# A change to a kernel

A Trainium2 kernel in raw Bass. Each change is traced through the code before it is run; then its result is given, and at the end why.

## The inputs

From the reference program:

~~~python
D_MODEL = 1024
BATCH = 1
SEQ = 256
DEPTH = 2
GRID_W = 64
CTX_LEN = 256
FNET_GROUPS = 4
FNET_GROUP_DIM = 128
FNET_WIDTH = FNET_GROUPS * FNET_GROUP_DIM
NA_HEADS = 8
NA_HEAD_DIM = 64
NA_WIDTH = NA_HEADS * NA_HEAD_DIM
NA_KH = 8
NA_KW = 16
NA_SCALE = NA_HEAD_DIM ** -0.5
MLA_HEADS = 8
MLA_Q_LORA = 256
MLA_KV_LORA = 128
MLA_NOPE_DIM = 64
MLA_ROPE_DIM = 32
MLA_V_DIM = 64
MLA_WIDTH = MLA_HEADS * MLA_V_DIM
MLA_SCALE = (MLA_NOPE_DIM + MLA_ROPE_DIM) ** -0.5
ATTN_BLOCK = 128
ROPE_BASE = 10000.0
N_BRANCH = 3
BRANCH_DIM = 512
FFN_HIDDEN = -(-8 * D_MODEL // (3 * 256)) * 256
NORM_EPS = 1e-5
DEEPNORM_ALPHA = (2 * DEPTH) ** 0.25
DEEPNORM_BETA = (8 * DEPTH) ** -0.25
IN_SIZES = (FNET_WIDTH, NA_WIDTH, NA_WIDTH, NA_WIDTH, MLA_Q_LORA, MLA_KV_LORA, MLA_ROPE_DIM, N_BRANCH * D_MODEL)
IN_DIM = int(sum(IN_SIZES))
IN_OFFSETS = [int(v) for v in np.cumsum(IN_SIZES)[:-1]]
N_MIXERS = 2
N_LAYERS_A = (DEPTH + N_MIXERS - 1) // N_MIXERS
LRU_WIDTH = D_MODEL
def setup_inputs(seed=0):
    out = dict(first_inputs(seed))
    for name, value in second_inputs(seed + 1).items():
        if name != "x":
            out[name + "_2"] = value
    return out
def setup_inputs(seed=0):
    import zlib
    import numpy as np
    out = dict(_drawn_inputs(seed))
    spreads = {}
    factors = {'c_ctx': 3.597,
     'b_mod': 3.173,
     'mla_q_norm_g': 8.0,
     'mla_kv_norm_g': 8.0,
     'w_qr': 4.685,
     'na_rpb': 8.0,
     'norm_mix_g_2': 3.459,
     'lru_b_y_2': 8.0,
     'lru_b_in_2': 6.433,
     'lru_conv_b_2': 5.9,
     'lru_b_a_2': 8.0,
     'lru_b_x_2': 8.0,
     'lru_b_out_2': 22.759,
     'norm_ffn_g_2': 3.703,
     'pool_scale_2': 4.201}
    for name, (base, spread) in spreads.items():
        noise = np.random.default_rng([zlib.crc32(name.encode()), seed]).standard_normal(out[name].shape)
        drawn = base * np.exp(spread * noise) if base else spread * noise
        out[name] = jnp.asarray(drawn.astype(out[name].dtype))
    for name, factor in factors.items():
        out[name] = (out[name] * factor).astype(out[name].dtype)
    return out
~~~

## The kernel

This version passes the check below. Parts that the changes do not touch are left out, as marked.

~~~python
from contextlib import ExitStack
import numpy as np
import concourse.bass as bass
from concourse import mybir
F32 = mybir.dt.float32
F32R = mybir.dt.float32r
ALU = mybir.AluOpType
ACT = mybir.ActivationFunctionType
AX = mybir.AxisListType
P = 128
D = 1024
KT = D // P
SEQ = 256
CTX = 256
TOK = SEQ + CTX
GRID_W = 64
# ... lines 17 to 22 left out
ALPHA = 4 ** 0.25
FFN = 2816
FFN2 = 4096
RPB_RUN = 5 * 31 + GRID_W
C_ID, C_COS, C_SIN, C_WIN, C_ROT, C_SEL = 0, 128, 384, 640, 704, 736
# ... lines 28 to 44 left out
def constants():
# ... lines 46 to 50 left out
    for half in range(2):
# ... lines 52 to 56 left out
    col = np.arange(P) % GRID_W
# ... lines 58 to 71 left out
    for half in range(2):
        rows = slice(half * P, half * P + P)
        at = C_DFT + 256 + half * SEQ
# ... lines 75 to 85 left out
class Counts:
# ... lines 87 to 89 left out
        self.count = {n: 0 for n in own}
        self.turn, self.stride = None, {}
        self.bank = {}
    def s(self, name):
        return self.start[name]
    def value(self, name, value):
        if self.turn is not None and self.stride.get(name):
            assert value > 0, (name, value)
            return self.turn * self.stride[name] + value
        assert value > 0 or self.dry, (name, value)
        return value
    def at(self, name, further=0):
        return self.value(name, self.start[name] + further)
    def own(self, name):
        return self.value(name, self.count[name])
    def up(self, name, by=1):
        assert name in self.names, name
        self.count[name] += by
        return self.sems[name]
# ... lines 109 to 117 left out
def build(nc, A, out, const):
# ... lines 119 to 129 left out
    X = sb("X", [P, KT, TOK])
    AH = sb("AH", [P, KT, TOK], F32R)
    AL = sb("AL", [P, KT, TOK], F32R)
    SH = sb("SH", [P, 4, KT, P], F32R)
    SL = sb("SL", [P, 4, KT, P], F32R)
    RAW = [sb(f"RAW{p}", [P, KT, 2 * P]) for p in range(2)]
    SIDE = sb("SIDE", [P, KT, 512])
    YH = sb("YH", [P, 4, TOK], F32R)
    YL = sb("YL", [P, 4, TOK], F32R)
    MACC = sb("MACC", [P, KT, TOK])
    VEC = sb("VEC", [P, 4, P])
    MODT = sb("MODT", [P, 4, 48, 3])
    CC = sb("CC", [P, KT, 32])
    CON = sb("CON", [P, C_KEEP])
    ONES = sb("ONES", [P, P])
    MODROW = sb("MODROW", [P, 512])
    DER = sb("DER", [P, 12, KT])
    SM = sb("SM", [P, 16])
    REG = offset[0]
    def reg(name, at, shape, dt=F32):
        return sb(name, shape, dt, at=REG + 4 * at)
    FT = reg("FT", 0, [P, 4, TOK])
    U = reg("U", 2048, [P, 2, 4, 256])
    DFT = reg("DFT", 4096, [P, 1280])
# ... lines 154 to 157 left out
    RPB = reg("RPB", 10240, [P, HEADS, RPB_RUN])
# ... lines 159 to 163 left out
    CQ = reg("CQ", 11264, [P, 2, TOK])
# ... lines 165 to 167 left out
    PR = reg("PR", 10240, [P, 2, TOK])
    PTS = reg("PTS", 11264, [P, 2, 4, 256])
    GATE = reg("GATE", 11264, [P, 4, TOK])
# ... lines 171 to 182 left out
    XIN = nc.alloc_sbuf_tensor_at("XIN", [P, 4, D], F32, offset=16512 + 16384 * 5 + 16384 * 3)
    VROWS = reg("VROWS", 8192, [P, 4, P])
# ... lines 185 to 198 left out
    sem = {n: stack.enter_context(nc.semaphore(n)) for names in OWN.values() for n in names}
    Y8H, Y8L = (y[:, :, :].rearrange("p a b -> p (a b)").rearrange("p (k n) -> p k n", k=KT) for y in (YH, YL))
    IDENT = CON[:, C_ID:C_ID + P]
# ... lines 202 to 223 left out
    class Side:
        def __init__(self, mat, chunk, per_turn=0):
            self.mat, self.chunk, self.per_turn = mat, chunk, per_turn
        def at(self, K):
            return self.chunk if not self.per_turn or K.turn is None else K.turn * self.per_turn + self.chunk
# ... lines 229 to 237 left out
        def pe_rows(self, e, K, j):
            e.wait_ge(sem["side_loaded"], K.at("side_loaded", 16 * (j + 1)))
            if K.s("side_added") + j:
                e.wait_ge(sem["side_added"], K.at("side_added", j))
            for b in (4, 5):
                reader, count = K.bank[b]
                e.wait_ge(sem[reader], K.value(reader, count))
            for k in range(KT):
                g = k % 4
                ins = e.matmul(PS[4][32 * g:32 * g + 32, :], CC[:, k, :], SIDE[:, k, :], start=k < 4, stop=k >= 4)
            ins.then_inc(K.up("side_rows"), 1)
        def act(self, e, K, j):
            e.wait_ge(sem["side_rows"], K.at("side_rows", j + 1))
            e.activation(MODROW[:, :], PS[4][:, :], ACT.Copy).then_inc(K.up("side_row_copied"), 1)
        def pe_turn(self, e, K, j):
            e.wait_ge(sem["side_row_copied"], K.at("side_row_copied", j + 1))
            for q in range(4):
                ins = e.matmul(PS[5][:, 3 * q:3 * q + 3], MODROW[:, q * P:(q + 1) * P], CON[:, C_SEL:C_SEL + 3],
                               start=True, stop=True)
            ins.then_inc(K.up("side_turned"), 1)
            for b in (4, 5):
                K.bank[b] = ("side_added", K.s("side_added") + j + 1)
        def dve(self, e, K, j):
            e.wait_ge(sem["side_turned"], K.at("side_turned", j + 1))
            c = self.at(K)
            name, first = bmod[self.mat]
# ... lines 264 to 266 left out
            bias = VEC[:, t, bass.ds(4 * c + (r + first), 4)] if dyn else VEC[:, t, r + first + 4 * c:r + first + 4 * c + 4]
            ps = PS[5][:, 0:12].rearrange("p (q v) -> p q v", v=3)
            e.tensor_tensor(dst, ps, bias.unsqueeze(2).to_broadcast([P, 4, 3]), ALU.add) \
                .then_inc(K.up("side_added"), 1)
    class SideOnly:
# ... lines 272 to 276 left out
        def pe(self, e, K):
            for j, s in enumerate(self.sides):
                s.pe_rows(e, K, j)
                s.pe_turn(e, K, j)
        def act(self, e, K):
            for j, s in enumerate(self.sides):
                s.act(e, K, j)
# ... lines 284 to 288 left out
    class Unit:
        kt = KT
        func = ACT.Copy
        offs = (0, P, 0, P)
        read = "aaaa"
        rhs = (AH, AL)
        tokens = (0, TOK)
        nxt = None
        ready = None
# ... lines 298 to 304 stand in the diff
            self.tokens = tokens or self.tokens
            self.offs = offs or self.offs
            self.rhs = rhs or self.rhs
# ... lines 308 to 313 stand in the diff
            return self.tokens
        def sp(self, e, K):
            for p in range(2):
                if K.s("products"):
                    e.wait_ge(sem["weight_low"], K.at("weight_low", 2 * p - 6))
                e.dma_start(RAW[p][:, 0:self.kt, :], self.src(K, p)).then_inc(K.up(f"pair{p}_loaded", 16), 16)
            if self.side:
                self.side.sp(e, K, 0)
        def split_act(self, e, K, m, ahead):
            p = m // 2
            e.wait_ge(sem[f"pair{p}_loaded"], K.at(f"pair{p}_loaded", (32 if ahead else 16)))
            kt, o = self.kt, self.offs[m]
            e.activation(SH[:, m, 0:kt, :], RAW[p][:, 0:kt, o:o + P], ACT.Copy).then_inc(K.up("weight_high"), 1)
        def split_dve(self, e, K, m, ahead):
            p = m // 2
            e.wait_ge(sem["weight_high"], K.at("weight_high", m + 1))
# ... lines 330 to 355 stand in the diff
                    fa += 1
                    K.bank[m] = ("act_read", fa)
                else:
                    fd += 1
                    K.bank[m] = ("dve_read", fd)
        def moving(self, m, k, c0, c1):
            return self.rhs[0][:, k, c0:c1], self.rhs[1][:, k, c0:c1]
        def freed(self, m):
# ... lines 364 to 374 stand in the diff
                if self.nxt:
# ... lines 376 to 382 stand in the diff
        def read_act(self, e, K, m):
            pass
        def read_dve(self, e, K, m):
            pass
    class First(SideOnly):
        def __init__(self, unit):
            self.unit = unit
        def sp(self, e, K):
            pass
        pe = pool = sp
        def act(self, e, K):
            for m in range(4):
                self.unit.split_act(e, K, m, False)
# ... lines 396 to 398 left out
    class Columns(Unit):
        def src(self, K, p):
            c = self.cols[p]
            if self.per_turn and K.turn is not None:
                return rows(self.w)[:, self.krow:self.krow + self.kt, bass.ds(K.turn * self.per_turn + c, 256)]
            return rows(self.w)[:, self.krow:self.krow + self.kt, c:c + 256]
    class Copied(Columns):
        read = "aaaa"
        def read_act(self, e, K, m):
            c0, c1 = self.wide(m)
            e.activation(self.dst(m), PS[m][:, 0:c1 - c0], self.func, scale=self.scale).then_inc(K.up("act_read"), 1)
# ... lines 410 to 417 left out
    class Values(Columns):
        read = "aaaa"
        hold = True
        def pe(self, e, K):
            for m in range(4):
                e.wait_ge(sem["weight_low"], K.at("weight_low", m - 3))
            for t in range(4):
                reader, count = K.bank[t]
                e.wait_ge(sem[reader], K.value(reader, count))
                for k in range(KT):
                    xh, xl = (a[:, k, t * P:(t + 1) * P] for a in (AH, AL))
                    e.matmul(PS[t][:, :], xh, SH[:, :, k, :], start=k == 0, stop=False)
                    e.matmul(PS[t][:, :], xh, SL[:, :, k, :], start=False, stop=False)
                    ins = e.matmul(PS[t][:, :], xl, SH[:, :, k, :], start=False, stop=k == KT - 1)
                ins.then_inc(K.up("products"), 1)
# ... lines 433 to 438 left out
    class Branch(Columns):
        kt = 4
        read = "dddd"
        rhs = (YH, YL)
        def read_dve(self, e, K, m):
            c0, c1 = self.tokens
            i = self.half * 4 + m
            acc, gate, ps = MACC[:, i, c0:c1], GATE[:, m, c0:c1], PS[m][:, 0:c1 - c0]
            e.wait_ge(sem["act_read"], K.at("act_read", -4 + m + 1))
            if self.b == 0:
                e.tensor_tensor(acc, ps, gate, ALU.mult).then_inc(K.up("dve_read"), 1)
                return
            tmp = HT[:, m % 2, c0:c1]
            e.tensor_tensor(tmp, ps, gate, ALU.mult).then_inc(K.up("dve_read"), 1)
# ... lines 453 to 455 left out
            if self.b == 2:
                e.tensor_copy(HH[:, i, c0:c1], acc).then_inc(K.up("dve_done"), 1)
                e.wait_ge(sem["dve_done"], K.own("dve_done"))
                e.tensor_tensor(HL[:, i, c0:c1], acc, HH[:, i, c0:c1].bitcast(F32), ALU.subtract) \
                    .then_inc(K.up("hidden_low"), 1)
    def stats_pool(e, K, first, tiles, c0, c1, mean, ready):
        for n, k in enumerate(tiles):
            e.wait_ge(sem[ready], K.at(ready, n + 1))
            z = X[:, k, c0:c1]
            if first and n == 0:
                if mean:
                    e.tensor_copy(S1[:, c0:c1], z).then_inc(K.up("pool_done"), 1)
                e.tensor_tensor(S2[:, c0:c1], z, z, ALU.mult).then_inc(K.up("pool_done"), 1)
                e.wait_ge(sem["pool_done"], K.own("pool_done"))
            else:
                if mean:
                    e.tensor_tensor(S1[:, c0:c1], S1[:, c0:c1], z, ALU.add).then_inc(K.up("pool_done"), 1)
                e.tensor_tensor(SQ[:, c0:c1], z, z, ALU.mult).then_inc(K.up("pool_done"), 1)
                e.wait_ge(sem["pool_done"], K.own("pool_done"))
                e.tensor_tensor(S2[:, c0:c1], S2[:, c0:c1], SQ[:, c0:c1], ALU.add).then_inc(K.up("pool_done"), 1)
                e.wait_ge(sem["pool_done"], K.own("pool_done"))
    class Residual(Columns):
        read = "dddd"
        stats = True
        def read_dve(self, e, K, m):
            i = self.tile0 + m
            c0, c1 = self.tokens
            if self.bias:
                tmp = HT[:, m % 2, 0:SEQ]
                e.tensor_scalar(tmp, PS[m][:, 0:SEQ], vec(self.bias, i), self.scale(0, i), ALU.add, ALU.mult) \
                    .then_inc(K.up("dve_done"), 1)
                e.wait_ge(sem["dve_done"], K.own("dve_done"))
                e.tensor_tensor(X[:, i, 0:SEQ], X[:, i, 0:SEQ], tmp, ALU.add).then_inc(K.up("dve_read"), 1)
                return
            for s, c in enumerate(range(c0, c1, SEQ)):
                ins = e.scalar_tensor_tensor(out=X[:, i, c:c + SEQ], in0=PS[m][:, c:c + SEQ], scalar=self.scale(s, i),
# ... lines 492 to 497 stand in the diff
        def pool(self, e, K):
            if self.stats:
                c0, c1 = self.tokens
                stats_pool(e, K, self.first, range(self.tile0, self.tile0 + 4), c0, c1, self.mean,
                           "dve_read")
    class UpGated(Columns):
        read = "aadd"
        def src(self, K, p):
            w = rows(A["w_ffn_gate" if p == 0 else "w_ffn_up"][self.layer])
            if self.per_turn and K.turn is not None:
                return w[:, :, bass.ds(K.turn * self.per_turn + self.col, 256)]
            return w[:, :, self.col:self.col + 256]
        def read_act(self, e, K, m):
            if m < 2:
                c0, c1 = self.tokens
                e.wait_ge(sem["dve_read"], K.at("dve_read", m - 1))
                e.activation(SG[:, m, c0:c1], PS[m][:, 0:c1 - c0], ACT.Silu).then_inc(K.up("act_read"), 1)
        def read_dve(self, e, K, m):
            if m < 2:
                return
            c0, c1 = self.tokens
            j = m - 2
            h = self.h0 + j
            e.wait_ge(sem["act_read"], K.at("act_read", j + 1))
            e.tensor_tensor(HT[:, j, c0:c1], PS[m][:, 0:c1 - c0], SG[:, j, c0:c1], ALU.mult).then_inc(K.up("dve_read"), 1)
            e.wait_ge(sem["dve_read"], K.own("dve_read"))
            e.tensor_copy(HH[:, h, c0:c1], HT[:, j, c0:c1]).then_inc(K.up("dve_done"), 1)
            e.wait_ge(sem["dve_done"], K.own("dve_done"))
            e.tensor_tensor(HL[:, h, c0:c1], HT[:, j, c0:c1], HH[:, h, c0:c1].bitcast(F32), ALU.subtract) \
                .then_inc(K.up("hidden_low"), 1)
            e.wait_ge(sem["hidden_low"], K.own("hidden_low"))
    class UpSquared(Columns):
        read = "dddd"
        tokens = (0, SEQ)
        def read_act(self, e, K, m):
            e.activation(SG4[:, m, :], PS[m][:, 0:SEQ], ACT.Relu).then_inc(K.up("act_read"), 1)
        def read_dve(self, e, K, m):
            h = self.h0 + m
            e.wait_ge(sem["act_read"], K.at("act_read", m + 1))
            ht = HT4[:, m, :]
            e.scalar_tensor_tensor(out=ht, in0=PS[m][:, 0:SEQ], scalar=0.0, in1=SG4[:, m, :], op0=ALU.max,
                                   op1=ALU.mult).then_inc(K.up("dve_read"), 1)
            e.wait_ge(sem["dve_read"], K.own("dve_read"))
            e.tensor_copy(HH[:, h, 0:SEQ], ht).then_inc(K.up("dve_done"), 1)
            e.wait_ge(sem["dve_done"], K.own("dve_done"))
            e.tensor_tensor(HL[:, h, 0:SEQ], ht, HH[:, h, 0:SEQ].bitcast(F32), ALU.subtract).then_inc(K.up("hidden_low"), 1)
    SG4 = SG[:, :, :].rearrange("p a b -> p (a b)").rearrange("p (m n) -> p m n", n=SEQ)
    HT4 = HT[:, :, :].rearrange("p a b -> p (a b)").rearrange("p (m n) -> p m n", n=SEQ)
# ... lines 546 to 552 stand in the diff
                return w[:, bass.ds(K.turn * self.per_turn + self.krow, self.kt), c:c + 256]
            return w[:, self.krow:self.krow + self.kt, c:c + 256]
    class Norm:
        def __init__(self, tokens=(0, TOK), mean=True, write_x=True, to="a", eps=LN_EPS, stats=False, prep=None,
                     g=None, b=None, sc=None, sh=None):
            self.tokens, self.mean, self.write_x, self.to, self.eps = tokens, mean, write_x, to, eps
            self.stats = stats
            self.prep, self.g, self.b, self.sc, self.sh = prep, g, b, sc, sh
        def sp(self, e, K):
            pass
        def pe(self, e, K):
            c0, c1 = self.tokens
            e.wait_ge(sem["pool_done"], K.at("pool_done"))
            for b in (4, 5):
                reader, count = K.bank[b]
                e.wait_ge(sem[reader], K.value(reader, count))
            if self.mean:
                e.matmul(PS[4][:, 0:c1 - c0], ONES[:, :], S1[:, c0:c1], start=True, stop=True)
            e.matmul(PS[5][:, 0:c1 - c0], ONES[:, :], S2[:, c0:c1], start=True, stop=True).then_inc(K.up("sums_done"), 1)
            for b in (4, 5):
                K.bank[b] = ("var_done", K.s("var_done") + 1)
        def dve(self, e, K):
# ... lines 575 to 606 left out
            for k in range(KT):
                if k + 1 < KT:
                    centre(k + 1)
                if self.to == "a":
# ... lines 611 to 614 left out
                    e.tensor_tensor(AL[:, k, c0:c1], a, AH[:, k, c0:c1].bitcast(F32), ALU.subtract) \
                        .then_inc(K.up("input_low"), 1)
        def act(self, e, K):
# ... lines 618 to 620 left out
            for k in range(KT):
# ... lines 622 to 626 left out
                if self.to == "a":
                    if k >= 2:
                        e.wait_ge(sem["input_low"], K.at("input_low", k - 1))
# ... lines 630 to 633 left out
                    for s, c in enumerate(range(c0, c1, SEQ)):
                        last = c + SEQ == c1
                        at = c - c0
                        e.activation(A32[:, k % 2, c:c + SEQ], src[:, at:at + SEQ], ACT.Identity,
                                     bias=self.sh(s, k), scale=self.sc(s, k)) \
                            .then_inc(K.up("modulated" if last else "act_done"), 1)
# ... lines 640 to 653 left out
    class LoadTransform(Load):
        def act(self, e, K):
            e.wait_ge(sem["input_low"], K.at("input_low"))
            if K.s("products"):
                e.wait_ge(sem["products"], K.at("products"))
                e.wait_ge(sem["hidden_low"], K.at("hidden_low"))
            e.dma_start(DFT[:, :], const[:, C_DFT:C_DFT + 1280]).then_inc(K.up("constants_loaded", 16), 16)
    class LoadRpb(Load):
        def __init__(self, layer):
            self.layer = layer
        def act(self, e, K):
            e.wait_ge(sem["dve_read"], K.at("dve_read"))
            e.wait_ge(sem["products"], K.at("products"))
            flat = A["na_rpb"].rearrange("l h a b -> (l h a b)")
            for r in range(2):
                first = flat.offset + self.layer * 3720 + 464 - (10 - r) * 31 - 15 - 63
                src = bass.AP(flat.tensor, first, [[1, GRID_W], [465, HEADS], [1, RPB_RUN]])
                e.dma_start(RPB[64 * r:64 * r + 64, :, :], src).then_inc(K.up("rpb_loaded", 16), 16)
    class LoadLatentWeights(Load):
        def __init__(self, layer):
            self.layer = layer
        def act(self, e, K):
            e.wait_ge(sem["side_rows"], K.at("side_rows"))
            w_uq, w_qr = (A[n][self.layer].rearrange("(k p) (h c) -> p k h c", p=P, h=HEADS) for n in ("w_uq", "w_qr"))
            for k in range(2):
                e.dma_start(W96[:, k, :, 0:64], w_uq[:, k]).then_inc(K.up("latent_w_loaded", 16), 16)
                e.dma_start(W96[:, k, :, 64:96], w_qr[:, k]).then_inc(K.up("latent_w_loaded", 16), 16)
            e.dma_start(WUK, A["w_uk"][self.layer]).then_inc(K.up("latent_w_loaded", 16), 16)
            e.dma_start(WUV, A["w_uv"][self.layer]).then_inc(K.up("latent_w_loaded", 16), 16)
    class LoadWindows(Load):
        def act(self, e, K):
            e.wait_ge(sem["dve_read"], K.at("dve_read"))
            e.wait_ge(sem["products"], K.at("products"))
            e.wait_ge(sem["hidden_low"], K.at("hidden_low"))
            src = const[:, C_POOL:C_ALL].rearrange("p (g n) -> p g n", g=4)
            e.dma_start(PINV[:, :, :], src).then_inc(K.up("constants_loaded", 16), 16)
    class Fourier:
# ... lines 691 to 695 left out
        def pe(self, e, K):
            e.wait_ge(sem["act_read"], K.at("act_read"))
            e.wait_ge(sem["constants_loaded"], K.at("constants_loaded"))
            for b in (4, 5, 6, 7):
                reader, count = K.bank[b]
                e.wait_ge(sem[reader], K.value(reader, count))
            for s in range(self.streams):
                for tt in range(2):
                    for gp in range(2):
# ... lines 705 to 708 left out
                        for g in range(2):
                            ins = e.matmul(PS[4 + b][:, 256 * g:256 * g + 256],
                                           FT[:, 2 * gp + g, s * SEQ + tt * P:s * SEQ + tt * P + P],
                                           DFT[:, 0:256], start=True, stop=True)
                        ins.then_inc(K.up("features_done"), 1)
                for gp in range(2):
                    e.wait_ge(sem["features_copied"], K.at("features_copied", 4 * s + 4))
                    for g in range(2):
                        for tt in range(2):
# ... lines 718 to 720 left out
                            ins = e.matmul(y, u[:, P:2 * P], DFT[:, 768 + tt * SEQ:768 + (tt + 1) * SEQ],
                                           start=False, stop=tt == 1)
                    ins.then_inc(K.up("tokens_done"), 1)
# ... lines 724 to 727 left out
        def act(self, e, K):
            for s in range(self.streams):
                for tt in range(2):
                    for gp in range(2):
                        n = 4 * s + 2 * tt + gp
                        e.wait_ge(sem["features_done"], K.at("features_done", n + 1))
                        if s:
                            e.wait_ge(sem["tokens_done"], K.at("tokens_done", 2 * s))
                        e.activation(U[:, tt, 2 * gp:2 * gp + 2, :], PS[4 + 2 * tt + gp][:, :].rearrange(
                      "p (g n) -> p g n", g=2), ACT.Copy).then_inc(K.up("features_copied"), 1)
                for gp in range(2):
                    e.wait_ge(sem["tokens_done"], K.at("tokens_done", 2 * s + gp + 1))
                    e.activation(YH[:, 2 * gp:2 * gp + 2, s * SEQ:(s + 1) * SEQ],
                                 PS[4 + gp][:, :].rearrange("p (g n) -> p g n", g=2), ACT.Copy) \
                        .then_inc(K.up("branch_high"), 1)
# ... lines 743 to 749 left out
    class Bias:
# ... lines 751 to 753 left out
        def dve(self, e, K):
            e.wait_ge(sem["rpb_loaded"], K.at("rpb_loaded"))
            e.wait_ge(sem["act_read"], K.at("act_read"))
            for h in range(HEADS):
                base = RPB[:, h, 0:RPB_RUN]
# ... lines 759 to 761 left out
    class Attention:
# ... lines 763 to 777 left out
        def pe(self, e, K):
            V = NV if self.kind == "na" else MV
# ... lines 780 to 783 left out
            for b in (4, 5, 6, 7):
                reader, count = K.bank[b]
                e.wait_ge(sem[reader], K.value(reader, count))
# ... lines 787 to 794 left out
            def turn(n):
# ... lines 796 to 800 left out
                for j in range((c1 - c0) // P):
                    ins = e.transpose(PS[5][:, j * P:(j + 1) * P], PR[:, n % 2, j * P:(j + 1) * P], IDENT)
                ins.then_inc(K.up("probs_turned"), 1)
            def values(g):
# ... lines 805 to 812 left out
                for j in range(tiles):
                    ins = e.matmul(o, V[:, c0 // P + j, 64 * h:64 * h + 64], PTS[:, g % 2, j, :], start=j == 0,
                                   stop=j == tiles - 1)
                ins.then_inc(K.up("values_done"), 1)
# ... lines 817 to 831 left out
        def act(self, e, K):
            n_steps = len(self.steps)
            def exp(n):
# ... lines 835 to 839 left out
                e.activation(PR[:, n % 2, 0:c1 - c0], PS[6 + n % 2][:, 0:c1 - c0], ACT.Exp,
                             bias=SM[:, n % 2:n % 2 + 1], accum_out=SM[:, 2 + n % 2:3 + n % 2]) \
# ... lines 842 to 851 left out
            def out(pair):
                t, tok, cols = self.outputs(pair)
                e.wait_ge(sem["values_done"], K.at("values_done", 2 * pair + 2))
                e.activation(YH[:, t, tok], PS[4][:, cols], ACT.Copy).then_inc(K.up("branch_high"), 1)
# ... lines 856 to 863 left out
        def dve(self, e, K):
            n_steps = len(self.steps)
            def maximum(n):
# ... lines 867 to 869 left out
                ps = PS[6 + n % 2]
# ... lines 871 to 885 left out
            def out(pair):
                t, tok, cols = self.outputs(pair)
# ... lines 888 to 900 left out
    class Latent:
# ... lines 902 to 906 left out
        def pe(self, e, K):
            nq = self.nq
            for b in (4, 5, 6, 7):
                reader, count = K.bank[b]
                e.wait_ge(sem[reader], K.value(reader, count))
# ... lines 912 to 921 left out
            for h in range(HEADS):
# ... lines 923 to 927 left out
                ins.then_inc(K.up("qkv_done"), 1)
# ... lines 929 to 947 left out
        def act(self, e, K):
            nq = self.nq
            e.wait_ge(sem["act_read"], K.own("act_read"))
            for t in range(2):
                e.activation(SQ3[:, t, 0:nq], CQ[:, t, 0:nq], ACT.Square).then_inc(K.up("act_done"), 1)
            e.activation(SQ3[:, 2, :], CKV[:, :], ACT.Square).then_inc(K.up("act_done"), 1)
            e.wait_ge(sem["var_done"], K.at("var_done", 1))
            e.activation(RT[:, 0, 0:nq], RT[:, 0, 0:nq], ACT.Sqrt).then_inc(K.up("root_done"), 1)
            e.activation(RT[:, 1, :], RT[:, 1, :], ACT.Sqrt).then_inc(K.up("root_done"), 1)
            for h in range(HEADS):
                e.wait_ge(sem["qkv_done"], K.at("qkv_done", 2 * h + 1))
                e.activation(Q96[0:96, h, 0:nq], PS[4 + 2 * (h % 2)][0:96, 0:nq], ACT.Copy, scale=MLA_SCALE) \
                    .then_inc(K.up("queries_copied"), 1)
            for t in range(4):
                e.wait_ge(sem["qkv_done"], K.at("qkv_done", 17 + t))
                if t == 0:
                    e.wait_ge(sem["squares_summed"], K.at("squares_summed", 1))
                    e.wait_ge(sem["latent_normed"], K.at("latent_normed", 3))
                e.activation(MV[:, t, :], PS[4 + 2 * (t % 2)][:, :], ACT.Copy).then_inc(K.up("queries_copied"), 1)
# ... lines 967 to 1009 left out
    class Start:
        def sp(self, e, K):
            pass
        def act(self, e, K):
            e.dma_start(CON[:, :], const[:, 0:C_KEEP]).then_inc(K.up("constants_loaded", 16), 16)
            e.wait_ge(sem["dve_done"], K.at("dve_done", 1))
            for name, n in VECTORS:
                t, r = place[name]
                src = A[name].rearrange(DIMS[len(A[name].shape)]).rearrange("(n p) -> n p", p=P)
                e.dma_start(VROWS[r:r + n, t, :], src).then_inc(K.up("constants_loaded", 16), 16)
            e.dma_start(XIN[:, 0:2, :], A["x"][0].rearrange("(t p) d -> p t d", p=P)).then_inc(K.up("tokens_loaded", 16), 16)
            e.dma_start(XIN[:, 2:4, :], A["ctx"][0].rearrange("(t p) d -> p t d", p=P)) \
                .then_inc(K.up("tokens_loaded", 16), 16)
            e.wait_ge(sem["copied_out"], K.at("copied_out", 1))
            e.wait_ge(sem["dve_done"], K.at("dve_done", 4))
            for v, name in enumerate(("c", "c_ctx", "c_2")):
                e.activation(CC[:, :, v], vec(name, 0, 8), ACT.Silu).then_inc(K.up("silu_done"), 1)
# ... lines 1027 to 1037 left out
        def pe(self, e, K):
            e.wait_ge(sem["constants_loaded"], 16 * (1 + len(VECTORS)))
            for t in range(4):
                ins = e.transpose(PS[6][:, t * P:(t + 1) * P], VROWS[:, t, :], IDENT)
            ins.then_inc(K.up("vectors_turned"), 1)
            e.wait_ge(sem["tokens_loaded"], 32)
            for k in range(KT):
                if k >= 4:
                    e.wait_ge(sem["dve_read"], K.at("dve_read", k - 3))
                for t in range(4):
                    ins = e.transpose(PS[k % 4][:, t * P:(t + 1) * P], XIN[:, t, k * P:(k + 1) * P], IDENT)
                ins.then_inc(K.up("x_turned"), 1)
# ... lines 1050 to 1057 left out
    class Lru:
# ... lines 1059 to 1061 left out
        def act(self, e, K):
            e.wait_ge(sem["lambda_done"], K.at("lambda_done"))
            e.wait_ge(sem["act_read"], K.own("act_read"))
            for k in range(KT):
                e.activation(LT[:, k, :], LA[:, k, :], ACT.Tanh, scale=DER[:, 7, k:k + 1]).then_inc(K.up("act_done"), 1)
            e.wait_ge(sem["act_done"], K.own("act_done"))
            for k in range(KT):
                e.activation(LA[:, k, :], LA[:, k, :], ACT.Exp, scale=DER[:, 6, k:k + 1]).then_inc(K.up("decay_done"), 1)
            e.wait_ge(sem["one_minus_a2"], K.at("one_minus_a2", 1))
            e.activation(LT[:, :, :], LT[:, :, :], ACT.Sqrt).then_inc(K.up("decay_done"), 1)
        def dve(self, e, K):
# ... lines 1073 to 1092 left out
            for k in range(KT):
                e.tensor_tensor(AL[:, k, 0:SEQ], XC[:, k, :], AH[:, k, 0:SEQ].bitcast(F32), ALU.subtract) \
                    .then_inc(K.up("input_low"), 1)
    class Conv(Copied):
# ... lines 1097 to 1100 left out
        def read_dve(self, e, K, m):
# ... lines 1102 to 1116 left out
            e.tensor_tensor(Y8L[:, i, :], xc, Y8H[:, i, :].bitcast(F32), ALU.subtract).then_inc(K.up("hidden_low"), 1)
    class Blocks(Columns):
        kt = 2
        tokens = (0, SEQ)
        ready = ("hidden_low", False)
        def src(self, K, p):
            return rows(self.w[2 * self.u + p])
        def moving(self, m, k, c0, c1):
            i = 2 * (2 * self.u + m // 2) + k
            return Y8H[:, i, :], Y8L[:, i, :]
# ... lines 1127 to 1134 left out
    class Pooling:
# ... lines 1136 to 1138 left out
        def dve(self, e, K):
# ... lines 1140 to 1145 left out
            last = 16 + SEQ
            src = None
            for g in range(4):
# ... lines 1149 to 1151 left out
                if g == 0:
                    e.tensor_copy(PS2[:, :, 16:last], PA[:, :, :]).then_inc(K.up("dve_done"), 1)
# ... lines 1154 to 1167 left out
                e.tensor_tensor(Y8L[:, lo:lo + 2, :], PA[:, lo:lo + 2, :], Y8H[:, lo:lo + 2, :].bitcast(F32),
                                ALU.subtract).then_inc(K.up("hidden_low"), 1)
                e.wait_ge(sem["hidden_low"], K.own("hidden_low"))
    class Finish:
        def pool(self, e, K):
            pass
        def pe(self, e, K):
            for b in range(4):
                reader, count = K.bank[b]
                e.wait_ge(sem[reader], K.value(reader, count))
            e.wait_ge(sem["x_normed"], K.at("x_normed"))
            for t in range(2):
                for half in range(2):
                    for j in range(4):
                        ins = e.transpose(PS[2 * t + half][:, j * P:(j + 1) * P],
                                          OUTT[:, 4 * half + j, t * P:(t + 1) * P], IDENT)
                    ins.then_inc(K.up("x_turned"), 1)
# ... lines 1185 to 1188 left out
        def act(self, e, K):
            for n in range(1, 4, 2):
                e.wait_ge(sem["x_turned"], K.at("x_turned", n + 1))
                e.activation(OUTS[:, n // 2, 512:1024], PS[n][:, :], ACT.Copy).then_inc(K.up("act_done"), 1)
# ... lines 1193 to 1199 left out
    class LruConst:
# ... lines 1201 to 1203 left out
        def dve(self, e, K):
            lam = vec("lru_lambda_2", 0, 8)
            w, z, y, q, m = (DER[:, j, :] for j in (8, 9, 10, 11, 5))
            def st(ins):
                ins.then_inc(K.up("dve_done"), 1)
# ... lines 1209 to 1226 left out
        def act(self, e, K):
            e.wait_ge(sem["lambda_done"], K.at("lambda_done", 1))
            e.activation(DER[:, 8, :], DER[:, 8, :], ACT.Exp, scale=-1.0).then_inc(K.up("silu_done"), 1)
# ... lines 1230 to 1253 left out
    def prep_pool(e, K):
        e.wait_ge(sem["side_added"], K.own("side_added"))
        e.tensor_tensor(DER[:, 3, :], mod(3, 2, 2), vec("pool_scale_2", 0, 8), ALU.mult).then_inc(K.up("dve_done"), 1)
        e.wait_ge(sem["dve_done"], K.own("dve_done"))
    seq = []
    wi = [A["w_in"][l] for l in range(2)]
    def sides(layer):
        return iter(SIDES[layer])
    SIDES = {
# ... lines 1263 to 1270 stand in the diff
    start = Start()
    seq.append(start)
    seq.append(SideOnly(Side(0, 0)))
    seq.append(("loop", 3, [SideOnly(Side(0, 1, 1))]))
    for l in range(2):
        N = TOK if l == 0 else SEQ
        streams = N // SEQ
        tok = (0, N)
        it = sides(l)
        if l == 0:
            seq.append(Norm(tokens=tok, g=lambda k: DER[:, 0, k:k + 1], b=lambda k: DER[:, 1, k:k + 1],
# ... lines 1282 to 1288 stand in the diff
        seq.append(Fourier(streams))
        def merge(b):
            for half in range(2):
                g0 = 2464 + b * D + half * 512
                seq.append(Copied(w=wi[l], cols=(g0, g0 + 256), tokens=tok, side=next_side(it), func=ACT.Sigmoid,
                                  dst=lambda m, N=N: GATE[:, m, 0:N]))
                seq.append(Branch(w=A["w_branch"][l][b], cols=(half * 512, half * 512 + 256), tokens=tok, b=b,
                                  half=half, ready=("branch_low", False)))
        merge(0)
        seq.append(Copied(w=wi[l], cols=(512, 768), tokens=tok, side=next_side(it), scale=NA_SCALE,
                          dst=lambda m, N=N: NQ[:, m, 0:N]))
        seq.append(Copied(w=wi[l], cols=(1024, 1280), side=next_side(it), dst=lambda m: NK[:, m, :]))
        seq.append(LoadRpb(l))
        seq.append(Values(w=wi[l], cols=(1536, 1792), side=next_side(it)))
        seq.append(Bias())
        seq.append(Attention("na", streams))
        merge(1)
        small = Compressed(w=wi[l], cols=(2048, 2304), offs=(0, P, 0, 64), tokens=tok,
                       dst=lambda m, N=N: (CQ[:, 0, 0:N], CQ[:, 1, 0:N], CKV[:, :], KR[:, :])[m])
        seq.append(LoadLatentWeights(l))
        seq.append(small)
        seq.append(Latent(l, N))
        seq.append(Attention("mla", streams))
        merge(2)
        for half in range(2):
            seq.append(Residual(w=A["w_out"][l], cols=(half * 512, half * 512 + 256), tokens=tok, rhs=(HH, HL),
                                ready=("hidden_low", False), side=next_side(it), tile0=4 * half, first=half == 0,
                                scale=lambda s, i: DER[:, 4 + s, i:i + 1], prep=prep_gain(l, 2, streams) if half == 0 else None))
        seq.append(Norm(tokens=tok, g=lambda k: DER[:, 0, k:k + 1], b=lambda k: DER[:, 1, k:k + 1],
                        sc=lambda s, k: DER[:, 2 + s, k:k + 1], sh=lambda s, k, l=l: mod(l, 3, s, k),
                        prep=prep_ln("ln1_g", "ln1_b", 8 * l, ALPHA, l, 4, streams)))
# ... lines 1320 to 1338 stand in the diff
                        to=None if final else "a", stats=final,
                        prep=prep_ln("ln2_g", "ln2_b", 8 * l, 1.0 if final else ALPHA, None if final else 1, 1, 2)))
    lat = (0, SEQ)
    def rms(gname, row, mat, chunk, **kw):
        return Norm(tokens=lat, mean=False, write_x=False, eps=RMS_EPS, sc=lambda s, k: DER[:, 2, k:k + 1],
# ... lines 1344 to 1362 stand in the diff
    seq.append(LruConst())
    seq.append(Lru())
    seq += [Residual(w=A["lru_w_out_2"][0], cols=(half * 512, half * 512 + 256), tokens=lat, tile0=4 * half,
                     first=half == 0, mean=False, bias="lru_b_out_2", ready=("input_low", True),
                     scale=lambda s, i: mod(2, 2, 2, i)) for half in range(2)]
    seq.append(rms("norm_ffn_g_2", 0, 2, 3))
    mlp(0)
    seq.append(rms("norm_mix_g_2", 8, 3, 0, to="pool"))
    seq.append(LoadWindows())
    seq.append(Pooling())
    pool_units = [PoolBlocks(w=A["pool_w_2"][0], u=u, tile0=4 * u, first=u == 0, mean=False, prep=prep_pool if u == 0 else None,
                             scale=lambda s, i: DER[:, 3, i:i + 1]) for u in range(2)]
    seq += pool_units
    seq.append(rms("norm_ffn_g_2", 8, 3, 3))
    mlp(1)
    seq.append(Norm(tokens=lat, mean=False, write_x=False, eps=RMS_EPS, to="out", g=lambda k: vec("final_norm_g_2", k)))
    seq.append(Finish())
# ... lines 1380 to 1385 left out
    units = [s for turns, g in groups for s in g if isinstance(s, Unit)]
# ... lines 1387 to 1412 left out
        for engine in ENGINES:
# ... lines 1414 to 1416 left out
def write_programs(groups, sems, nc, stack):
    starts, strides, banks = count_signals(groups, sems)
    def program(engine, eng):
        K = Counts(eng, sems, OWN[engine])
        for gi, (turns, sections) in enumerate(groups):
# ... lines 1422 to 1426 left out
            elif any(stride[n] for n in K.names):
                if engine == "pe":
                    for b, (reader, v) in sorted(banks[gi].items()):
                        if v > begin[reader]:
                            before, count = K.bank[b]
                            eng.wait_ge(sems[before], count)
# ... lines 1433 to 1476 left out
~~~

## The check

Each version is built for the chip and then run in the instruction-level simulator with its race detector on. The run must end, and the outputs must be finite and agree with the reference within bounds. A version can fail by a data race, a semaphore race, a deadlock, NaN or inf, wrong values, a read of memory that it has not written, or a refusal by the build. The simulator fills memory that was never written with NaN and refuses most reads of bytes that still belong to an earlier tile. The race detector takes semaphore waits and drains, with what follows from them, as order. Queue order serves between TensorE's matmuls and transposes, except in the row-tile case below; on another engine it does not order a compute instruction's write after an earlier compute instruction's read, whatever the distance. It also counts as data races, when nothing orders them, two engines on one PSUM bank and 32-partition quadrant, reads included; two matmuls from different row tiles of one tiling mode into one bank and quadrant; and two Pool instructions in which different Q7 cores both read or both write the same 16 partitions, the cores being counted from each operand's start partition. A wait on an engine's compute instruction covers its earlier compute instructions. Most reads of SBUF or PSUM bytes last written under another tensor's name are refused, padding included.

## Change 1, to the kernel above

~~~diff
--- before.py
+++ after.py
@@ -298,7 +298,8 @@
         hold = False
         def __init__(self, w=None, cols=None, tokens=None, offs=None, rhs=None, rhs_count=KT, side=None, ready=None,
                      dst=None, func=None, scale=1.0, layer=0, col=0, h0=0, krow=0, kt=None, per_turn=0, tile0=0, b=0,
-                     half=0, u=0, first=True, stats=None, mean=True, bias=None, prep=None):
+                     half=0, u=0, first=True, stats=None, mean=True, bias=None, prep=None,
+                     by_k=False, late=0):
             self.w, self.cols, self.rhs_count, self.side, self.dst, self.scale = w, cols, rhs_count, side, dst, scale
             self.layer, self.col, self.h0, self.krow, self.per_turn, self.tile0 = layer, col, h0, krow, per_turn, tile0
             self.b, self.half, self.u, self.first, self.mean, self.bias, self.prep = b, half, u, first, mean, bias, prep
@@ -308,6 +309,7 @@
             self.ready = ready or self.ready
             self.func = func or self.func
             self.kt = kt or self.kt
+            self.by_k, self.late = by_k, late
             if stats is not None:
                 self.stats = stats
         def wide(self, m):
@@ -330,26 +332,42 @@
             kt, o = self.kt, self.offs[m]
             e.tensor_tensor(SL[:, m, 0:kt, :], RAW[p][:, 0:kt, o:o + P], SH[:, m, 0:kt, :].bitcast(F32),
                             ALU.subtract).then_inc(K.up("weight_low"), 1)
+        def order(self):
+            first = 4 if self.by_k else 2 if self.late else 0
+            early = 0 if self.by_k else self.kt - self.late
+            steps = [(m, k) for m in range(first) for k in range(early)]
+            if self.by_k:
+                steps += [(m, k) for k in range(early, self.kt) for m in range(first)]
+            else:
+                steps += [(m, k) for m in range(first) for k in range(early, self.kt)]
+            return steps + [(m, k) for m in range(first, 4) for k in range(self.kt)]
         def pe(self, e, K):
-            for m in range(4):
-                if m == 1 and self.side:
+            waited = -1
+            if self.side and self.by_k:
+                self.side.pe_rows(e, K, 0)
+            for m, k in self.order():
+                if self.side and (m, k) == (1, 0) and not self.by_k:
                     self.side.pe_rows(e, K, 0)
-                if m == 2 and self.side:
+                if self.side and (m, k) == (3, 0) and not self.by_k:
                     self.side.pe_turn(e, K, 0)
-                e.wait_ge(sem["weight_low"], K.at("weight_low", m - 3))
-                reader, count = K.bank[m]
-                e.wait_ge(sem[reader], K.value(reader, count))
                 c0, c1 = self.wide(m)
                 ps = PS[m][:, 0:c1 - c0]
-                for k in range(self.kt):
-                    xh, xl = self.moving(m, k, c0, c1)
-                    if m == 0 and self.ready:
-                        producer, per_k = self.ready
-                        e.wait_ge(sem[producer], K.at(producer, k + 1 - self.rhs_count if per_k else 0))
-                    e.matmul(ps, SH[:, m, k, :], xh, start=k == 0, stop=False)
-                    e.matmul(ps, SH[:, m, k, :], xl, start=False, stop=False)
-                    ins = e.matmul(ps, SL[:, m, k, :], xh, start=False, stop=k == self.kt - 1)
-                ins.then_inc(K.up("products"), 1)
+                xh, xl = self.moving(m, k, c0, c1)
+                if k == 0:
+                    e.wait_ge(sem["weight_low"], K.at("weight_low", m - 3))
+                    reader, count = K.bank[m]
+                    e.wait_ge(sem[reader], K.value(reader, count))
+                if k > waited and self.ready:
+                    producer, per_k = self.ready
+                    e.wait_ge(sem[producer], K.at(producer, k + 1 - self.rhs_count if per_k else 0))
+                    waited = k
+                e.matmul(ps, SH[:, m, k, :], xh, start=k == 0, stop=False)
+                e.matmul(ps, SH[:, m, k, :], xl, start=False, stop=False)
+                ins = e.matmul(ps, SL[:, m, k, :], xh, start=False, stop=k == self.kt - 1)
+                if k == self.kt - 1:
+                    ins.then_inc(K.up("products"), 1)
+            if self.side and self.by_k:
+                self.side.pe_turn(e, K, 0)
             fa, fd = K.s("act_read"), K.s("dve_read")
             for m in range(4):
                 if self.read[m] == "a":
@@ -364,11 +382,13 @@
             return 4 if self.hold else m + 1
         def act(self, e, K):
             for m in range(4):
+                if self.side and not self.hold and m == (0 if self.by_k else 1):
+                    self.side.act(e, K, 0)
                 e.wait_ge(sem["products"], K.at("products", self.freed(m)))
                 if self.nxt:
                     self.nxt.split_act(e, K, m, True)
                 self.read_act(e, K, m)
-                if m == 1 and self.side:
+                if m == 3 and self.side and self.hold:
                     self.side.act(e, K, 0)
         def dve(self, e, K):
             for m in range(4):
@@ -376,7 +396,7 @@
                     self.nxt.split_dve(e, K, m, True)
                 e.wait_ge(sem["products"], K.at("products", m + 1))
                 self.read_dve(e, K, m)
-                if m == 2 and self.side:
+                if m == 3 and self.side:
                     self.side.dve(e, K, 0)
         def pool(self, e, K):
             pass
@@ -492,6 +512,8 @@
                                              in1=X[:, i, c:c + SEQ], op0=ALU.mult, op1=ALU.add)
                 ins.then_inc(K.up("dve_read" if c + SEQ == c1 else "dve_done"), 1)
         def dve(self, e, K):
+            if self.first and self.stats:
+                e.wait_ge(sem["pool_done"], K.at("pool_done"))
             if self.prep:
                 self.prep(e, K)
             super().dve(e, K)
@@ -546,7 +568,7 @@
     class Down(Residual):
         rhs = (HH, HL)
         stats = False
-        ready = ("hidden_low", False)
+        ready = ("hidden_low", True)
         def src(self, K, p):
             w, c = rows(self.w), self.cols[p]
             if self.per_turn and K.turn is not None:
@@ -1263,8 +1285,8 @@
         0: [(0, c) for c in range(4, 12)] + [(2, c) for c in range(4)],
         1: [(2, c) for c in range(9, 12)] + [(3, c) for c in range(9)],
     }
-    def up_gated(l, tokens, col, h0, per, side):
-        return UpGated(layer=l, tokens=tokens, col=col, h0=h0, per_turn=per, side=side, ready=("input_low", True))
+    def up_gated(l, tokens, col, h0, per, side, by_k=False):
+        return UpGated(by_k=by_k, layer=l, tokens=tokens, col=col, h0=h0, per_turn=per, side=side, ready=("input_low", True))
     def next_side(it):
         s = next(it, None)
         return Side(*s) if s else None
@@ -1282,7 +1304,7 @@
                             sc=lambda s, k: DER[:, 2 + s, k:k + 1], sh=lambda s, k: mod(0, 0, s, k),
                             prep=prep_ln("ln_in_g", "ln_in_b", 0, ALPHA, 0, 1, 2)))
         seq.append(LoadTransform())
-        seq.append(Copied(w=wi[l], cols=(0, 256), tokens=tok, side=next_side(it), ready=("input_low", True),
+        seq.append(Copied(w=wi[l], cols=(0, 256), tokens=tok, side=next_side(it), ready=("input_low", True), by_k=True,
                           dst=lambda m, N=N: FT[:, m, 0:N]))
         if l == 0:
             first_unit = seq[-1]
@@ -1320,19 +1342,16 @@
         assert next(it, None) is None, "a modulation chunk has no place"
         def down(krow, kt, half, per, side, last):
             return Down(w=A["w_ffn_down"][l], cols=(half * 512, half * 512 + 256), tokens=tok, krow=krow, kt=kt,
-                        rhs_count=kt, per_turn=per, side=side, tile0=4 * half, first=half == 0, stats=last,
+                        rhs_count=kt, per_turn=per, side=side, tile0=4 * half, first=half == 0, stats=last, late=0 if half else 2,
                         scale=lambda s, i: DER[:, 4 + s, i:i + 1],
                         prep=prep_gain(l, 5, streams) if half == 0 else None)
-        body = [up_gated(l, tok, 256 * u, 2 * u, 1024, None) for u in range(4)]
-        body += [down(0, 8, half, 8, None, False) for half in range(2)]
-        if l == 0:
-            for u in range(6):
-                body[u].side = Side(1, u, 6)
+        hosted = [(2, c) for c in range(4, 9)] if l == 0 else [(3, 9), (3, 10), (3, 11)]
+        hosted = [Side(*c) for c in hosted] + [None] * (5 - len(hosted))
+        seq += [up_gated(l, tok, 2048 + 256 * u, 2 * u, 0, hosted[u], by_k=u == 0) for u in range(3)]
+        seq += [down(16, 6, half, 0, hosted[3 + half], False) for half in range(2)]
+        body = [up_gated(l, tok, 256 * u, 2 * u, 1024, Side(1, u, 6) if l == 0 else None) for u in range(4)]
+        body += [down(0, 8, half, 8, Side(1, 4 + half, 6) if l == 0 else None, True) for half in range(2)]
         seq.append(("loop", 2, body))
-        last = [(2, c) for c in range(4, 9)] if l == 0 else [(3, 9), (3, 10), (3, 11)]
-        tail_sides = [Side(*c) for c in last] + [None] * (5 - len(last))
-        seq += [up_gated(l, tok, 2048 + 256 * u, 2 * u, 0, tail_sides[u]) for u in range(3)]
-        seq += [down(16, 6, half, 0, tail_sides[3 + half], True) for half in range(2)]
         final = l == 1
         seq.append(Norm(tokens=tok, g=lambda k: DER[:, 0, k:k + 1], b=lambda k: DER[:, 1, k:k + 1],
                         sc=lambda s, k: DER[:, 2 + s, k:k + 1], sh=lambda s, k: mod(1, 0, s, k),
@@ -1344,19 +1363,20 @@
                     sh=lambda s, k: mod(mat, chunk, 2, k), prep=prep_rms(gname, row, mat, chunk + 1), **kw)
     def mlp(layer):
         w1, w2 = A["ffn_w1_2"][layer], A["ffn_w2_2"][layer]
-        def part(base, per, last):
-            units = [UpSquared(w=w1, cols=(base * P + 512 * u, base * P + 512 * u + 256), per_turn=per * P, h0=4 * u,
+        def part(base, per, first):
+            units = [UpSquared(by_k=first and u == 0, w=w1, cols=(base * P + 512 * u, base * P + 512 * u + 256), per_turn=per * P, h0=4 * u,
                                ready=("input_low", True)) for u in range(2)]
             units += [Down(w=w2, cols=(half * 512, half * 512 + 256), tokens=lat, krow=base, kt=8, per_turn=per,
-                           tile0=4 * half, first=half == 0, stats=last, mean=False,
+                           tile0=4 * half, first=half == 0, stats=not first, mean=False, rhs_count=8,
+                           late=0 if half else 4,
                            scale=lambda s, i: mod(2 + layer, 5, 2, i)) for half in range(2)]
             return units
-        seq.append(("loop", 3, part(0, 8, False)))
-        seq.extend(part(24, 0, True))
+        seq.extend(part(0, 0, True))
+        seq.append(("loop", 3, part(8, 8, False)))
     seq.append(rms("norm_mix_g_2", 0, 2, 0))
     for half in range(2):
         seq.append(Gelu(w=A["lru_w_y_2"][0], cols=(half * 512, half * 512 + 256), tokens=lat, ready=("input_low", True),
-                        tile0=4 * half))
+                        tile0=4 * half, by_k=half == 0))
     seq += [Conv(w=A["lru_w_in_2"][0], cols=(half * 512, half * 512 + 256), tokens=lat, tile0=4 * half) for half in range(2)]
     seq += [GateBlocks(w=A["lru_w_a_2"][0], u=u, dst=LA, bias="lru_b_a_2") for u in range(2)]
     seq += [GateBlocks(w=A["lru_w_x_2"][0], u=u, dst=GI, bias="lru_b_x_2") for u in range(2)]
~~~

### Trace

1. Diff order.
 a. `Unit.__init__`: new `by_k` and `late`.
 b. `order()` and `pe`: matmul order over banks 0-3, waits on `weight_low`, `ready` and bank readers, and the places of `pe_rows`/`pe_turn` (banks 4, 5).
 c. `act`/`dve`: the side copy moves ahead of a `products` wait, or to m==3 with `hold`; the side add moves to m==3.
 d. `Residual.dve`: a wait on `pool_done` when `first and stats`.
 e. `Down.ready` becomes per k.
 f. `up_gated`, `Copied`, `Gelu` and `UpSquared` get `by_k`.
 g. Gated FFN: the 6-tile tail comes first, the two-turn loop last; loop Downs take `stats=True`.
 h. `mlp`: `part(0, 0, True)` first, then `("loop", 3, part(8, 8, False))`; loop Downs take `stats`.

2. `order()`. With `by_k`, first=4 and early=0, so steps run k=0: m=0..3, up to k=7: m=0..3. That is 32 steps, each pair once. With late=2, kt=6: (0,0..3), (1,0..3), (0,4..5), (1,4..5), then m=2 and m=3 whole. With late=4, kt=8, the split is 4 and 4. Without either, m runs outside k as before. The groups left open together lie in different banks, so the Trainium skill's rule that `first_mm` clears a bank's bits per bank and quadrant does no harm. Products still finish as m=0,1,2,3, so `products` m+1 keeps its meaning.

3. Is an operand read before its wait? `if k == 0` waits for `weight_low` and the bank reader for every m. `k > waited` waits for `ready` at each new k. In a late unit k=0..3 are waited under m=0 and serve m=1; k=4 is waited at (0,4). Closed.

4. `Down.ready` per k: `K.at("hidden_low", k + 1 - rhs_count)`. Tail: three `UpGated` units give six increments in order h=0..5, rhs_count=6, so k=0 waits for start-5, the first, and k=5 for start. Loop: four units, eight increments, rhs_count 8. `mlp`: two `UpSquared`, h=4u+m, eight increments, rhs_count 8. The second Down finds the same start, since Down raises no `hidden_low`. Each tile is covered.

5. Can the side circle? Plain unit: PE runs `pe_rows` at (1,0). ACT, after m=0, runs `side.act` on `side_rows`, then waits for products 2. PE runs `pe_turn` at (3,0) on `side_row_copied`, by then reachable. DVE adds after its m=3 read. In a late unit (1,0) precedes the end of m=0, and `pe_rows` asks only for the load, the earlier add and banks 4 and 5. With `by_k`, `pe_rows` leads, ACT copies before any products wait, and `pe_turn` ends. No circle. `Values.pe` places its side in left-out lines; with `hold`, ACT waited for all four products before the copy already, so the side must follow them there. Closed.

6. Statistics in the loop. Turn 0: Down half 0 writes X tiles 0-3, Pool reads them on `dve_read` and restarts S1 and S2 at n==0; half 1 adds tiles 4-7. Turn 1 writes X again. Does that race Pool's reads? `e.wait_ge(sem["pool_done"], K.at("pool_done"))` holds DVE until every earlier Pool instruction is done. Half 1 writes other tiles than Pool reads from half 0. The last turn restarts the sums on final X, so the values are right. The addresses of S1, S2 and SQ are left out.

7. Values of the reordering. Gated tail: columns 2048.., krow 16, kt 6; loop: columns 0 + 1024*turn, krow 8*turn. Together 22 tiles. `mlp`: base 0, then columns 1024 + 1024*turn, krow 8 + 8*turn, three turns: 32 tiles. Modulation chunks 2/4..8, 1/0..11 and 3/9..11 are all still placed; `prep_gain(l, 5)` needs matrix l, filled earlier. Closed.

8. Weights at the loop's end. A unit's weights are split by the unit before it: `self.nxt.split_act(e, K, m, True)` waits `pair{p}_loaded` at start+32, that is, its own load plus the next unit's. `sp` issues one load per pair per unit and turn. `nxt` is set in left-out lines that the diff does not touch. Before, every loop of Units was followed directly by a tail Unit of the same shape (kt=8, same `offs`), so one `nxt` on the last body unit served both the back edge and the exit. Now, after the gated loops the follower is layer 1's `Copied` or `Gelu`, kt 8: still the same. After `mlp(0)`'s loop the follower is `PoolBlocks`, with kt=2 if it keeps the value of `Blocks`, so the shapes may differ between back edge and exit.

9. After `mlp(1)`'s loop: `seq.append(Norm(...))` and `seq.append(Finish())`, no Unit. The last body unit is the last Unit of the kernel. Which `nxt` can serve it over three turns?
 If `nxt` stays `None` (class default), no split for `UpSquared` u=0 runs in turn 0's last Down. In turn 1 PE waits at (0,0) for `weight_low` of m=0, which counts a split nobody performed, and stops for ever.
 If `nxt` is body[0], turns 0 and 1 run: SP loads body[0] of the next turn. In turn 2, the last, ACT waits for `pair0_loaded` at start+32, while SP has issued only start+16: `Norm.sp` is `pass`, and no later Unit loads RAW. ACT stops before `read_act`, and DVE's `split_dve` stops on `weight_high` before its read; `dve_read` never rises, so Pool and the final Norm stop too.
 Could ACT go on past the wait? The printed `act` tests only `if self.nxt`, with no test of the turn. Only a peeled last turn in the left-out lines would save it, and no printed line shows one.

10. In the old order the final Unit was the straight-line tail Down, where `nxt` `None` is right and nothing follows. The move of the loop to the end removes exactly that.

11. Weighing. Orders, banks, sides, statistics and counts close. The remaining fault is the split-ahead chain at the end of the last loop: on printed lines either choice of `nxt` leaves a wait without its increment, on every schedule. The kt=2 follower of `mlp(0)` is a second, lesser risk, one of values. The forecast is a hang, with doubt left by the unseen linking lines.

Verdict before the run: it deadlocks (chance of passing: 36 in 100).

### Result

The version failed with a data race.

~~~text
RaceCondition: Single-core race (core 0)
WRITE(RAW0_54) without proper synchronization with prior op WRITE(RAW0_54) that updates pair0_loaded to 1728, but this WRITE only waited on pair0_loaded >= 1712. Both are SDMA packets (numbered per (queue, engine) ring, over the whole run, in the order their producers registered them): prior is packets on HWDGE queue of SP (qSPDynamicHW) engines 0,1,2,3,4,5,6,7,8,9,10,11,12,13,14,15 (#262 on engine 0); current is packets on HWDGE queue of SP (qSPDynamicHW) engines 0,1,2,3,4,5,6,7,8,9,10,11,12,13,14,15 (#264 on engine 0): same ring (engine 0), but no packet from #262 up to (not including) #264  [cut]
Prior Instruction I-905 :  SP DMACopy out=[dt.float32@RAW0_54_set:[[2048, 128], [256, 8], [1, 256]], R64[SP_bcreg0_lo:SP_bcreg0_hi]] in=[dt.float32@in_ffn_w2_2_set:R[SP_tmp_903][[1024, 128], [131072, 8], [1, 256]], R64[SP_bcreg0_lo:SP_bcreg0_hi]] queue=qSPDynamicHW mode=Copy oob_is_err=True cce_op=AluOpType.bypass single_packet=False ant_dge_precooked=True  update:S[pair0_loaded]+=16
Current Instruction I-851 :  SP DMACopy out=[dt.float32@RAW0_54_set:[[2048, 128], [256, 8], [1, 256]], R64[SP_bcreg0_lo:SP_bcreg0_hi]] in=[dt.float32@in_ffn_w1_2_set:R[SP_tmp_849][[4096, 128], [524288, 8], [1, 256]], R64[SP_bcreg0_lo:SP_bcreg0_hi]] queue=qSPDynamicHW mode=Copy oob_is_err=True cce_op=AluOpType.bypass single_packet=False ant_dge_precooked=True  update:S[pair0_loaded]+=16
~~~

## Trying a fix

Step 9 found it, at its branch where `nxt` stays `None`. `pair0_loaded` 1728 is the 108th load: turn 0's last Down of `mlp(1)`. Each turn then splits three units, so `weight_low` advances 12, not 16; turn 1's `UpSquared` load covers only 1712. A straight-line last part restores the follower, also after `mlp(0)`.

~~~diff
--- before.py
+++ after.py
@@ -1373,5 +1373,6 @@
             return units
         seq.extend(part(0, 0, True))
-        seq.append(("loop", 3, part(8, 8, False)))
+        seq.append(("loop", 2, part(8, 8, False)))
+        seq.extend(part(24, 0, False))
     seq.append(rms("norm_mix_g_2", 0, 2, 0))
     for half in range(2):
~~~

The loop covers tiles 8 to 23, the straight part 24 to 31. Its first `UpSquared` has the body's shape, so one `nxt` serves back edge and exit, and each turn makes 16 splits. The last Down may end without a successor, and `PoolBlocks` follows straight code. Statistics restart in the last part behind the `pool_done` wait. A wrong value hidden so far, or a slip in left-out linking lines, remains possible, but a pass is likely. Chance of passing: 86 in 100.

The patched version passed the check.

The pass bears out the missing split; that `nxt` is `None` is read from the message, as the linking lines are left out. The patch cures it, with no wait added, and gives up ending on the loop. After `mlp(0)` no follower was missing, since `PoolBlocks`, a Unit, stood there; the patch puts back one of the body's shape. The loop's Downs still gather statistics that the last part restarts. The patched version was not run on a chip.

## Why change 1 failed

The rule is in `sp`: `e.wait_ge(sem["weight_low"], K.at("weight_low", 2 * p - 6))` keeps a load into `RAW[p]` behind the load before it only if each Unit has had four splits done by its predecessor. Before the change, straight-line tail Units followed every loop of Units.

On a chip, the Trainium skill says, a later DMA's write is not ordered after an earlier one, even on one engine's queue.

The trace in hindsight. Step 9 reached the right place, the last Unit with `nxt` `None`, but drew a hang without counting. "PE waits at (0,0) for `weight_low` of m=0, which counts a split nobody performed" is false. With B the loop's starting count, `return self.turn * self.stride[name] + value` gives PE B+9 to B+12 in turn 1, already met by the splits of the old Down's weights. PE would multiply those stale weights. In `sp`, whose wait no step counted over this loop's turns, the same start gives B+6 for two successive RAW0 loads, hence the race. The `body[0]` branch keeps stride 16 and gives B+10, which contradicts the message.

Step 11's "either choice of `nxt` leaves a wait without its increment" falls with it. Its claim that the counts close is false too, and step 3's "Closed" does not hold for this loop.

Step 8's risk after `mlp(0)`, one of values, was not settled by the failing run, which got past that loop but stopped in `mlp(1)`, before any output was compared. The patched version lacks it there, since `part(24, 0, False)` follows the loop with `kt=8` Units.

To carry over. When a loop in a pipeline that prepares one unit ahead gets another follower, or none, recount the semaphore's increments per turn and put them into every wait on it, the buffer-reuse waits of the loads included. A missing increment can make such waits pass early instead of hanging.
